# A change to a kernel

A Trainium2 kernel in raw Bass. Each change is traced through the code before it is run; then its result is given, and at the end why.

## The inputs

From the reference program:

~~~python
D_MODEL = 1024
BATCH = 1
SEQ = 1024
DEPTH = 1
CONV_CH = D_MODEL // 2
CONV_WIDTH = 31
DA_HEADS = 4
DA_HEAD_DIM = 64
DA_V_DIM = 2 * DA_HEAD_DIM
ATTN_W = DA_HEADS * DA_V_DIM
N_BRANCH = 2
COL_CONV = 2 * CONV_CH
COL_Q = DA_HEADS * 2 * DA_HEAD_DIM
COL_K = DA_HEADS * 2 * DA_HEAD_DIM
COL_V = ATTN_W
COL_GATE = N_BRANCH * D_MODEL
IN_COLS = COL_CONV + COL_Q + COL_K + COL_V + COL_GATE
N_GROUPS = 4
EXPERTS_PER_GROUP = 8
N_EXPERTS = N_GROUPS * EXPERTS_PER_GROUP
TOP_K_IN_GROUP = 2
D_EXPERT = D_MODEL // 2
Q_BLOCK = 128
ROW_BLOCK = 128
EPS = 1e-6
HEAD_DIM = 64
RWKV_HEADS = 4
RWKV_N = 64
RWKV_W = RWKV_HEADS * RWKV_N
RWKV_DECAY_RANK = 64
RWKV_AAA_RANK = 64
RWKV_GATE_RANK = 128
RWKV_LN_EPS = 64e-5
MLSTM_HEADS = 4
MLSTM_DV = 64
MLSTM_DK = 32
MLSTM_W = MLSTM_HEADS * MLSTM_DV
MLSTM_CONV = 4
MLSTM_CHUNK = 64
GATE_SOFTCAP = 15.0
SWA_Q_HEADS = 4
SWA_KV_HEADS = 2
SWA_WINDOW = 128
SWA_W = SWA_Q_HEADS * HEAD_DIM
SWA_KV_W = SWA_KV_HEADS * HEAD_DIM
FOX_HEADS = 4
def setup_inputs(seed=0):
    out = dict(first_inputs(seed))
    for name, value in second_inputs(seed + 1).items():
        if name != "x":
            out[name + "_2"] = value
    return out
def setup_inputs(seed=0):
    import zlib
    import numpy as np
    out = dict(_drawn_inputs(seed))
    spreads = {}
    factors = {'lambda_q1': 3.038,
     'b_router_group': 3.118,
     'b_router_expert': 3.335,
     'rwkv_w_up_2': 4.029,
     'rwkv_ln_b_2': 6.377,
     'mlstm_conv_b_2': 4.361,
     'mlstm_b_i_2': 8.0,
     'swa_sinks_2': 42.885,
     'ffn_conv_b_2': 5.223}
    for name, (base, spread) in spreads.items():
        noise = np.random.default_rng([zlib.crc32(name.encode()), seed]).standard_normal(out[name].shape)
        drawn = base * np.exp(spread * noise) if base else spread * noise
        out[name] = jnp.asarray(drawn.astype(out[name].dtype))
    for name, factor in factors.items():
        out[name] = (out[name] * factor).astype(out[name].dtype)
    return out
~~~

## The kernel

This version passes the check below. Parts that the changes do not touch are left out, as marked.

~~~python
import math
from contextlib import ExitStack
import numpy as np
import concourse.bass as bass
from concourse import mybir
F32 = mybir.dt.float32
F32R = mybir.dt.float32r
I32 = mybir.dt.int32
U32 = mybir.dt.uint32
ACT = mybir.ActivationFunctionType
ALU = mybir.AluOpType
AX = mybir.AxisListType.X
P = 128
S = 1024
D = 1024
NT = S // P
KT = D // P
HALF = 512
# ... lines 19 to 27 left out
FT = DE // P
ROWS = 2 * S + EXPERTS * P
BLOCKS = ROWS // P
COL_QKV, COL_GATE = 1024, 2560
RW = 256
CHUNK = 32
ML0, SW0, FX0, N_IN = 1024, 1800, 2312, 3084
WINDOW = 128
DFF = 2816
# ... lines 37 to 70 left out
        off = 0
# ... lines 72 to 97 left out
        self.ps = ctx.enter_context(nc.psum_tensor("banks", [P, 8, HALF], F32))
# ... lines 99 to 108 left out
        self.ident_r, self.causal_r, self.causal_t_r = (self.sb(self.ctx, f"{name}_r", [P, P], F32R) for name in ("ident", "causal", "causal_t"))
    def sem(self, name):
        self.sems.append(self.nc.alloc_semaphore(name))
        return self.sems[-1]
# ... lines 113 to 116 left out
    def sb(self, scope, name, shape, dt=F32, side=None):
        return scope.enter_context(self.nc.sbuf_tensor(name, shape, dt, side=side))
    def dram(self, name, shape, dt=F32):
        return self.nc.dram_tensor(name, shape, dt).ap()
    def const(self, name):
        table, a, b = CONST_PLACES[name]
        return self.tables[table][:, a:b]
    def vec(self, name, j=0, n=1):
        tile, row, _ = self.vplaces[name]
# ... lines 126 to 133 left out
    turned, lam_landed, lam_dot, lam_exp = K.sem("rows_turned"), K.sem("lam_landed"), K.sem("lam_dot"), K.sem("lam_exp")
    loads = 0
    with ExitStack() as scope, nc.Block() as block:
        rows = K.sb(scope, "vector_rows", [P, tiles, P])
# ... lines 138 to 141 left out
        sources = []
# ... lines 143 to 154 left out
        def _(sp):
            sp.dma_start(K.tables["shape_consts"][:], A["shape_consts"]).then_inc(const_landed, 16)
            for j, name in enumerate(("lambda_q1", "lambda_q2", "lambda_k1", "lambda_k2")):
                sp.dma_start(lam4[:, j, :], A[name].to_broadcast([P, HD])).then_inc(lam_landed, 16)
            sp.wait_ge(zeroed, 1)
            for dst, src in sources:
                sp.dma_start(dst, src).then_inc(landed, 16)
        @block.tensor
        def _(pe):
            pe.wait_ge(const_landed, 16)
            pe.wait_ge(landed, 16 * len(sources))
            for t in range(tiles):
                mm = nc.tensor.transpose(K.ps[:, 0, t * P:(t + 1) * P], rows[:, t, :], K.const("ident"))
            mm.then_inc(turned, 1)
# ... lines 169 to 195 left out
def norm_and_turn(K, tag, x, gain, hi, lo, room, landed=None, keep=None):
    nc = K.nc
    squared, meaned, rooted, rated, begun = (K.sem(f"{tag}_{n}") for n in ("squared", "meaned", "rooted", "rated", "begun"))
    scaled, turned, gained, rounded = (K.sem(f"{tag}_{n}") for n in ("scaled", "turned", "gained", "rounded"))
# ... lines 200 to 204 left out
        whole = room.rearrange("p (b k n) -> p b k n", b=2, k=KT)
# ... lines 206 to 208 left out
            def _(sp):
                sp.dma_start(keep.rearrange("(t p) d -> p t d", p=P), x[:]).then_inc(x_kept, 16)
                sp.wait_ge(x_kept, 16)
# ... lines 212 to 274 left out
def project_columns(K, tag, weight, h_hi, h_lo, units, slabs, gates=None, vector=None, stores=None, beside=None):
    nc = K.nc
    stores = stores or {}
    U, C = len(units), KT * len(slabs)
# ... lines 279 to 398 left out
        def _(pool):
            for n, m in enumerate(sizes):
                pool.wait_ge(rounded, n + 1)
                nc.gpsimd.tensor_tensor(w_lo[:, n % 2, 0:m], w[:, n % 2, 0:m], w_hi[:, n % 2, 0:m].bitcast(F32), ALU.subtract) \
                    .then_inc(split, 1)
# ... lines 404 to 424 left out
    def tokens(tile, lead=0):
        return lambda h: tile[:, lead + h * HALF:lead + (h + 1) * HALF]
# ... lines 427 to 447 left out
    summed, centred, squared, varied, rooted, ready = (K.sem(f"cn_{n}") for n in
        ("summed", "centred", "squared", "varied", "rooted", "ready"))
# ... lines 450 to 492 left out
def group_norm_and_turn(K, tag, src, groups, gain, dst, gate=None):
# ... lines 494 to 496 left out
    squared, summed, meaned, rooted, scaled, turned, kept = (K.sem(f"{tag}_{n}") for n in
        ("squared", "summed", "meaned", "rooted", "scaled", "turned", "kept"))
# ... lines 499 to 504 left out
        def _(act):
            with act.Fori(0, NT // 2) as i:
                for b in range(2):
                    act.wait_ge(summed, i * 2 + (b + 1))
                    nc.scalar.activation(sq[:, b, :], src[:, i * 2 + b, :], ACT.Square).then_inc(squared, 1)
            act.wait_ge(meaned, 1)
            nc.scalar.activation(rstd[:], ss[:], ACT.Sqrt).then_inc(rooted, 1)
# ... lines 512 to 560 left out
def part_rows(K, tag, jobs, slots=None):
# ... lines 562 to 568 left out
        def _(act):
            for n, (src, _, _) in enumerate(jobs):
                if n >= count:
                    act.wait_ge(stored[n % count], 32 * (n // count))
                nc.scalar.activation(hi[0:src.shape[0], n % count, :], src, ACT.Copy).then_inc(rounded, 1)
        @block.vector
        def _(dve):
            for n, (src, _, _) in enumerate(jobs):
                m = src.shape[0]
                dve.wait_ge(rounded, n + 1)
                nc.vector.tensor_tensor(lo[0:m, n % count, :], src, hi[0:m, n % count, :].bitcast(F32), ALU.subtract).then_inc(split, 1)
        @block.sync
        def _(sp):
            for n, (src, to_hi, to_lo) in enumerate(jobs):
                sp.wait_ge(split, n + 1)
                sp.dma_start(to_hi, hi[0:src.shape[0], n % count, :].bitcast(F32)).then_inc(stored[n % count], 16)
                sp.dma_start(to_lo, lo[0:src.shape[0], n % count, :].bitcast(F32)).then_inc(stored[n % count], 16)
            for b in range(count):
                sp.wait_ge(stored[b], 32 * len(range(b, len(jobs), count)))
CHUNKS = [(half, j, max(half * HALF, j * P), (half + 1) * HALF - max(half * HALF, j * P))
          for half in range(2) for j in range(4 * (half + 1))]
def soft_attention(K, tag, q_tiles, k_tiles, values, v_col, dv, o, o_col, paired, exps_room, turned_room, decay=None):
# ... lines 591 to 601 left out
    hi_made, lo_made, filled, scored, peaked, exped, combined, turned, kept, weighed, finished = (K.sem(f"{tag}_{n}") for n in
        ("hi_made", "lo_made", "filled", "scored", "peaked", "exped", "combined", "turned", "kept", "weighed", "finished"))
# ... lines 604 to 625 left out
            def _(pool):
                pool.wait_ge(filled, 1)
                for i in range(pairs):
                    for x in range(2):
                        if i:
                            pool.wait_ge(scored, 2 * (NT * i - 1) + x + 1)
                        pool.dma_start(k2[(1 - x) * HD:(1 - x) * HD + 2, x, :], decay[2 * i + x]).then_inc(decay_landed, 16)
# ... lines 633 to 758 left out
            def finish(u):
                i, t = units[u]
                dve.wait_ge(weighed, u + 1)
                place = o[:, t, o_col + i * outs * dv:o_col + (i + 1) * outs * dv]
                nc.vector.tensor_tensor(place.rearrange("p (x n) -> p x n", x=outs), out_bank(u).rearrange("p (x n) -> p x n", x=outs),
                                        share[:, 0:outs, t].unsqueeze(2).to_broadcast([P, outs, dv]), ALU.mult).then_inc(finished, 1)
# ... lines 765 to 889 left out
    meaned, rooted, scaled, turned, kept, routed, biased = (K.sem(f"r_{n}") for n in
        ("meaned", "rooted", "scaled", "turned", "kept", "routed", "biased"))
# ... lines 892 to 979 left out
        self.K = K
# ... lines 981 to 984 left out
    def load(self, sp, name, e, slots, free=None, split=None):
# ... lines 986 to 1001 left out
        def _(dve):
            nc.vector.memset(nothing[:], 0.0).then_inc(zeroed, 1)
        @block.sync
        def _(sp):
            sp.wait_ge(zeroed, 1)
            width = nothing.shape[1]
            sp.dma_start(results[sure * P:ROWS].rearrange("(p b) (c d) -> p (b c) d", p=P, d=width),
                         nothing[:].unsqueeze(1).to_broadcast([P, (BLOCKS - sure) * D // width, width])).then_inc(cleared, 16)
# ... lines 1010 to 1012 left out
    exped, peaked, chosen, counted, placed, zeroed, cleared, scattered = (K.sem(f"c_{n}") for n in
        ("exped", "peaked", "chosen", "counted", "placed", "zeroed", "cleared", "scattered"))
    with ExitStack() as scope, nc.Block() as block:
        sb = lambda name, shape, dt=F32: K.sb(scope, f"c_{name}", shape, dt)
# ... lines 1017 to 1028 left out
        tokens, zeros = sb("tokens", [P, NT], I32), sb("zeros", [P, BLOCKS], I32)
# ... lines 1030 to 1116 left out
        def _(sp):
            sp.wait_ge(owned, 1)
            first, second = (experts.expert(sp, expert_of_block, n) for n in range(2))
            experts.load(sp, "w_gate_e", first, range(4))
            experts.load(sp, "w_up_e", first, range(4, 8))
            experts.load(sp, "w_gate_e", second, range(8, 12))
        @block.scalar
        def _(act):
            act.wait_ge(peaked, 1)
            nc.scalar.activation(gexp[:], gexp[:], ACT.Exp).then_inc(exped, 1)
            act.wait_ge(peaked, 2)
            nc.scalar.activation(gap[:], gap[:], ACT.Exp).then_inc(exped, 1)
# ... lines 1129 to 1131 left out
            nc.tensor.matmul(K.ps[:, 0, 0:NT * EXPERTS], K.const("before"), both[:].rearrange("p t e -> p (t e)"),
                             start=True, stop=False, skip_group_check=True)
# ... lines 1134 to 1155 left out
    turned, x_rounded, x_kept, w_rounded, w_split, consumed = (K.sem(f"e_{n}") for n in
        ("turned", "x_rounded", "x_kept", "w_rounded", "w_split", "consumed"))
    silued, gated, mid_turned, mid_rounded, mid_kept, y_kept = (K.sem(f"e_{n}") for n in
        ("silued", "gated", "mid_turned", "mid_rounded", "mid_kept", "y_kept"))
# ... lines 1160 to 1224 left out
                    last = nc.tensor.transpose(x_banks[:, k, :], xb[:, b, k * P:(k + 1) * P], K.const("ident"))
# ... lines 1226 to 1244 left out
                    last = nc.tensor.transpose(mid_bank[:, k * P:(k + 1) * P], mid[:, k * P:(k + 1) * P], K.const("ident"))
# ... lines 1246 to 1268 left out
                last = nc.tensor.transpose(x_banks[:, k, :], xb[:, 0, k * P:(k + 1) * P], K.const("ident"))
# ... lines 1270 to 1372 left out
            def step(i, b):
                n = i * 2 + b
                for j in range(12):
                    if j == 3:
                        gate_up(n + 1, stream(i, b, 0)[0])
                    if j == 5:
                        split_mid(n + 1)
                    if j == 11:
                        split_x(n + 2, b)
                    split_w(*stream(i, b, j))
# ... lines 1383 to 1410 left out
        def _(act):
            square_rows(K, "a", act, x, junk, added, 0)
        @block.gpsimd
        def _(pool):
            for t in range(NT):
                for c in range(2):
                    pool.indirect_dma_start(y[:, t, c, :], None, results,
                                            bass.IndirectOffsetOnAxis(ap=dest[:, 2 * t + c:2 * t + c + 1], axis=0)) \
                        .then_inc(gathered[t // 2], 16)
# ... lines 1420 to 1432 left out
    turned, kept, staged = K.sem(f"{tag}_turned"), K.sem(f"{tag}_kept"), K.sem(f"{tag}_staged")
# ... lines 1434 to 1436 left out
        def _(dve):
            with dve.Fori(0, NT // 2) as i:
                for b in range(2):
                    dve.wait_ge(turned, i * 2 + (b + 1))
                    nc.vector.tensor_copy(stage[:, b, :], src[:, i * 2 + b, :]).then_inc(staged, 1)
# ... lines 1442 to 1462 left out
    begun = K.sem(f"{tag}_squaring")
# ... lines 1464 to 1468 left out
def project_and_add(K, tag, srcT, depth, weight, gain_row, x, y, src, out, squares=False):
# ... lines 1470 to 1697 left out
def prepare_mixers(K, Z, R):
    nc, A = K.nc, K.A
    CAP, DK = 15.0, 32
    filtered, silued, saved = (K.sem(f"q_{n}") for n in ("filtered", "silued", "saved"))
    const_landed = K.sem("q_const_landed")
    landed, biased, capped, decayed, logged, summed, turned, rows_saved, spread, revealed, spread_kept = (K.sem(f"q_{n}") for n in
        ("landed", "biased", "capped", "decayed", "logged", "summed", "turned", "rows_saved", "spread", "revealed", "spread_kept"))
    with ExitStack() as scope, nc.Block() as block:
        sb = lambda name, shape: K.sb(scope, f"q_{name}", shape)
# ... lines 1707 to 1740 left out
                mm = nc.tensor.transpose(K.ps[:, 1, 4 * i:4 * i + 4], keys[:, 0, i * P:(i + 1) * P], K.const("ident")[0:4, 0:4])
# ... lines 1742 to 1788 left out
def window_attention(K, tag, q_rows, k_rows, v, v_col, o, o_col):
    nc = K.nc
    dk, DV, N = HD, 64, 2 * NT
    loaded = [K.sem(f"{tag}_loaded{x}") for x in range(2)]
    scored, peaked, exped, rated, turned, turned_kept, weighed, stored = (K.sem(f"{tag}_{n}") for n in
        ("scored", "peaked", "exped", "rated", "turned", "turned_kept", "weighed", "stored"))
    begun, rows_filled = K.sem(f"{tag}_begun"), K.sem(f"{tag}_rows_filled")
    with ExitStack() as scope, nc.Block() as block:
# ... lines 1797 to 1814 left out
        def _(sp):
            with sp.Fori(0, 2) as i:
                for x in range(2):
                    row = sp.snap((i * 2 + x) * dk)
                    sp.wait_ge(weighed, i * N + (NT * x + 1))
                    sp.dma_start(qh[0:dk, x, :], q_rows[bass.ds(row, dk), :]).then_inc(loaded[x], 16)
                    sp.dma_start(kh[0:dk, x, :], k_rows[bass.ds(row, dk), :]).then_inc(loaded[x], 16)
# ... lines 1822 to 1840 left out
                        mm = nc.tensor.transpose(turn_bank(n)[:, j * P:(j + 1) * P], p[:, s, j * P:(j + 1) * P], K.const("ident"))
# ... lines 1842 to 1885 left out
        def _(act):
# ... lines 1887 to 1890 left out
            with act.Fori(0, 2) as i:
# ... lines 1892 to 1904 left out
                def finish(n):
                    x, t, _, _, s = place(n)
                    act.wait_ge(rated, i * N + (n + 1))
                    act.wait_ge(weighed, i * N + (n + NT + 2))
                    act.sem_inc(begun, 1)
                    nc.scalar.activation(o[:, t, bass.ds(i * (2 * DV) + (x * DV + o_col), DV)], out_bank(n), ACT.Copy,
                                         scale=share[:, s:s + 1]).then_inc(stored, 1)
# ... lines 1912 to 1919 left out
def mlstm_attention(K, tag, R, values, v_col, o, o_col):
    nc = K.nc
    HM, DK, DV = 4, 32, 64
# ... lines 1923 to 1925 left out
    filled, staged, scored, exped, mixed, weighed, rated, stored, fetching, begun = (K.sem(f"{tag}_{n}") for n in
# ... lines 1927 to 1941 left out
    with ExitStack() as scope, nc.Block() as block:
# ... lines 1943 to 1952 left out
        def _(pool):
            pool.wait_ge(filled, 1)
            with pool.Fori(0, HM // 2) as i:
                for x in range(2):
# ... lines 1957 to 1959 left out
                    for n, (q_part, k_part) in enumerate((("hi", "hi"), ("lo", "hi"), ("hi", "lo"), ("lo", "lo"))):
                        rows = slice(n * DK, (n + 1) * DK)
# ... lines 1962 to 1995 left out
            def step(i, x, more):
                scores(i, x, 1)
                weigh(i, x, 0)
                if more:
                    scores(*following(i, x), 0)
                weigh(i, x, 1)
# ... lines 2002 to 2004 left out
        def _(act):
# ... lines 2006 to 2012 left out
            def finish(i, x, half):
                for t in range(4 * half, 4 * half + 4):
                    act.wait_ge(rated, i * 16 + (8 * x + t + 1))
                    act.sem_inc(begun, 1)
                    nc.scalar.activation(o[:, t, bass.ds((i * 2 + x) * DV + o_col, DV)], K.ps[:, 6 + t % 2, 0:DV], ACT.Copy,
                                         scale=share[:, t % 2:t % 2 + 1]).then_inc(stored, 1)
            def step(i, x, more):
                exps(i, x, 1)
                finish(i, x, 0)
                if more:
                    exps(*following(i, x), 0)
                finish(i, x, 1)
# ... lines 2025 to 2049 left out
            def step(i, x, more):
                mix(i, x, 1)
                rate(i, x, 0)
                if more:
                    mix(*following(i, x), 0)
                rate(i, x, 1)
            mix(0, 0, 0)
            each_head(dve, step)
def mixer_columns(Z, D):
# ... lines 2059 to 2066 left out
    def leaving(name, col, count, scale=1.0, func=ACT.Copy):
# ... lines 2068 to 2080 left out
    for t in range(NT):
        tokens = slice(t * P, (t + 1) * P)
# ... lines 2083 to 2085 left out
class RwkvGates:
    ORDER = (6, 7, 2, 3, 0, 1, 4, 5)
    def __init__(self, K, scope, z, zm, W, scratch):
        self.K, self.z, self.zm, self.W, self.scratch = K, z, zm, W, scratch
# ... lines 2090 to 2092 left out
        self.scored, self.cut, self.m_saved, self.m_loaded, self.solved, self.t_saved = (K.sem(f"rm_{n}") for n in
            ("scored", "cut", "m_saved", "m_loaded", "solved", "t_saved"))
        self.up, self.g_up = K.sb(scope, "rg_up", [P, RW]), K.sb(scope, "rg_g_up", [P, RW])
        self.rows = K.sb(scope, "rm_rows", [P, CHUNK, CHUNK])
# ... lines 2097 to 2102 left out
    def on_tensor(self, pe, u):
        K, nc, zm = self.K, self.K.nc, self.zm
# ... lines 2105 to 2113 left out
        if u == 3:
            pe.wait_ge(self.loaded, 48)
            pe.wait_ge(self.squashed, 2)
            low_rank(slice(0, 64)).then_inc(self.projected, 1)
        if u == 5:
            pe.wait_ge(self.gated, 2)
            low_rank(slice(64, P)).then_inc(self.projected, 1)
        if u == 7:
            pe.wait_ge(self.squares, 1)
            pe.wait_ge(self.gated, 4)
            pair_sums().then_inc(self.summed, 1)
        if u == 12:
            pe.wait_ge(self.squares, 2)
            pe.wait_ge(self.rooted, 1)
            pair_sums().then_inc(self.summed, 1)
        if u == 15:
            pe.wait_ge(self.spent, 1)
            each_bank(lambda j: self.g_up[:, j * P:(j + 1) * P], lambda j, tokens: zm[:, 7, tokens]).then_inc(self.projected, 1)
        if u in (17, 18):
            for t in range(4 * (u - 17), 4 * (u - 17) + 4):
# ... lines 2134 to 2137 left out
                for h in range(4):
                    rows = slice(64 * (h % 2), 64 * (h % 2) + 64)
                    tokens = slice(t * P, (t + 1) * P)
                    bank = 4 + 2 * (t % 2) + h % 2
                    mm = nc.tensor.matmul(K.ps[:, bank, (h // 2) * P:(h // 2 + 1) * P], self.W["kk"][rows, h // 2, tokens],
                                          self.W["b"][rows, h // 2, tokens], start=True, stop=True)
                mm.then_inc(self.scored, 1)
    def leave_banks(self, pe):
        pe.wait_ge(self.cut, NT)
    def on_scalar(self, act, n):
        K, nc, zm, A = self.K, self.K.nc, self.zm, self.K.A
# ... lines 2149 to 2155 left out
        if n == 2:
            act.wait_ge(self.mixed, 2)
            nc.scalar.activation(zm[0:64, 6, :], zm[0:64, 6, :], ACT.Tanh).then_inc(self.squashed, 1)
            nc.scalar.activation(zm[:, 7, :], zm[:, 7, :], ACT.Sigmoid).then_inc(self.squashed, 1)
# ... lines 2160 to 2166 left out
        if n == 8:
            act.wait_ge(self.summed, 1)
# ... lines 2169 to 2172 left out
        if n == 13:
            act.wait_ge(self.summed, 2)
            nc.scalar.activation(self.tmp, self.c, ACT.Exp, scale=-1.0).then_inc(self.exped, 1)
            act.drain()
            nc.scalar.activation(self.c, self.c, ACT.Exp).then_inc(self.exped, 1)
        if n == 16:
            act.wait_ge(self.projected, 3)
            act.wait_ge(self.spent, 1)
            for j in range(2):
                nc.scalar.activation(self.W["g"][:, j, :], self.banks()[:, j, :], ACT.Copy).then_inc(self.gated, 1)
        if n == 21:
            act.wait_ge(self.cut, NT)
            for q in range(4):
                for half in range(2):
                    tokens = slice(q * CHUNK, (q + 1) * CHUNK)
                    act.dma_start(self.scratch["minus"].rearrange("(c u) t s -> c t u s", c=4)[q, :, 16 * half:16 * half + 16, :],
                                  self.c[tokens, half, HALF:].rearrange("t (u s) -> t u s", s=CHUNK)).then_inc(self.m_saved, 16)
        if n == 22:
            act.wait_ge(self.m_saved, 16 * 8)
            act.dma_start(self.rows[:], self.scratch["minus"]).then_inc(self.m_loaded, 16)
        if n == 34:
            act.wait_ge(self.solved, 1)
            act.dma_start(self.scratch["inverse"], self.inverse()).then_inc(self.t_saved, 16)
        if n == 35:
            act.wait_ge(self.t_saved, 16)
    def inverse(self):
        return self.c[:, 1, :].rearrange("p (u t) -> p u t", t=CHUNK)
    def on_vector(self, dve, kept):
        K, nc, z, zm, W = self.K, self.K.nc, self.z, self.zm, self.W
        ts, tt, stt = nc.vector.tensor_scalar, nc.vector.tensor_tensor, nc.vector.scalar_tensor_tensor
        tmp, a, c, lw = self.tmp, self.a, self.c, self.lw
        r, k, v, kk, within = zm[:, 0:2, :], zm[:, 2:4, :], zm[:, 4:6, :], W["kk"], zm[:, 6, :]
        def mix(place):
# ... lines 2206 to 2210 left out
            for j in range(tile, tile + 2):
                stt(zm[:, j, :], zm[:, j, :], K.vec("rwkv_mu_2", j), z[:, j, 1:S + 1], ALU.mult, ALU.add).then_inc(self.mixed, 1)
# ... lines 2213 to 2219 left out
        tt(tmp, kk[:], kk[:], ALU.mult).then_inc(self.squares, 1)
# ... lines 2221 to 2246 left out
        tt(a, kk[:], a, ALU.mult)
        dve.wait_ge(self.exped, 3)
        dve.drain()
        tt(a, a, tmp, ALU.mult)
        tt(kk[:], kk[:], lw, ALU.mult)
        tt(k, k, tmp, ALU.mult)
        tt(r, r, c, ALU.mult)
# ... lines 2254 to 2262 stand in the diff
            masked = c[:, t % 2, 0:HALF].rearrange("p (h n) -> p h n", h=4)
            dve.wait_ge(self.scored, t + 1)
            for e in range(2):
                scores = K.ps[:, 4 + 2 * (t % 2) + e, 0:2 * P].rearrange("p (j n) -> p j n", j=2)
                stt(masked[:, e::2, :], scores, -1.0, below, ALU.mult, ALU.mult)
            dve.drain()
            nc.vector.tensor_reduce(self.minus(t), masked.rearrange("p h (c s) -> p h s c", s=CHUNK), AX, ALU.add).then_inc(self.cut, 1)
    def on_vector_last(self, dve):
        nc, rows, inv = self.K.nc, self.rows, self.inverse()
        prod = self.c[:, 0, :].rearrange("p (u t) -> p u t", t=CHUNK)
# ... lines 2273 to 2275 left out
        nc.vector.memset(self.c[:, 1, 0::CHUNK + 1], 1.0)
        for t in range(1, CHUNK):
            dve.drain()
            nc.vector.tensor_tensor(prod[:, 0:t, 0:t], rows[:, t, 0:t].unsqueeze(1).to_broadcast([P, t, t]),
                                    inv[:, 0:t, 0:t], ALU.mult)
            dve.drain()
            nc.vector.tensor_reduce(inv[:, 0:t, t], prod[:, 0:t, 0:t], AX, ALU.add)
        dve.drain()
        dve.sem_inc(self.solved, 1)
# ... lines 2285 to 2487 stand in the diff
    summed, centred, squared, meaned, rooted = (K.sem(f"rf_{n}") for n in ("summed", "centred", "squared", "meaned", "rooted"))
    with ExitStack() as scope, nc.Block() as block:
        sq = K.sb(scope, "rf_sq", [P, 2, S])
        var = K.sb(scope, "rf_var", [P, 2, S])
        def banks(n):
            return K.ps[:, n:n + 4, :].rearrange("p (j h) n -> p j (h n)", j=2)
        @block.tensor
        def _(pe):
            for n, src in enumerate((y, sq)):
                if n:
                    pe.wait_ge(squared, 1)
                for j in range(2):
                    for h in range(2):
                        mm = nc.tensor.matmul(K.ps[:, 4 * n + 2 * j + h, :], K.const("pair"), src[:, j, h * HALF:(h + 1) * HALF],
                                              start=True, stop=True)
                mm.then_inc(summed, 1)
        @block.vector
        def _(dve):
            stt = nc.vector.scalar_tensor_tensor
            dve.wait_ge(summed, 1)
            stt(y[:], banks(0), -1.0 / 64, y[:], ALU.mult, ALU.add).then_inc(centred, 1)
            dve.wait_ge(summed, 2)
# ... lines 2510 to 2522 left out
        def _(act):
            act.wait_ge(centred, 1)
            nc.scalar.activation(sq[:], y[:], ACT.Square).then_inc(squared, 1)
            act.wait_ge(meaned, 1)
            nc.scalar.activation(var[:], var[:], ACT.Sqrt).then_inc(rooted, 1)
def first_block(K, x, x_landed):
    x_dram = K.A["x"].rearrange("o s d -> (o s) d")
    rows, results = K.dram("expert_rows", (S, D)), K.dram("expert_results", (ROWS, D))
    table = K.dram("expert_table", (ROWS, 1), I32)
    flat = x[:].rearrange("p t d -> p (t d)")
    with ExitStack() as right, ExitStack() as scope:
        h_hi, h_lo = (K.sb(right, f"h1_{part}", [P, KT, S], F32R, side="right") for part in ("hi", "lo"))
        conv = K.sb(scope, "conv", [P, CT, S])
        nothing, cleared = K.sb(scope, "nothing", [P, 256]), K.sem("e_cleared")
        with ExitStack() as inner:
            whole = K.sb(inner, "n1_whole", [P, 2 * D])
# ... lines 2539 to 2569 left out
def mixers(K, h_hi, h_lo, h_scope, y_scope):
    nc = K.nc
    both = ("hi", "lo")
    R = {name: K.dram(name, (RW, S)) for name in ("fox_q", "fox_k", "swa_q", "swa_k", "mlstm_o")}
    R["values"], R["band"] = K.dram("mixer_values", (S, 3 * RW)), K.dram("window_band", (4, 3 * P))
    mlstm = {f"{r}_{part}": K.dram(f"mlstm_{r}_{part}", (P, S)) for r in "qk" for part in both}
    decay, mlstm["rise"] = K.dram("fox_decay", (4, 2, S)), K.dram("mlstm_rise", (4, 2, S))
    scratch = {n: K.dram(f"rwkv_{n}", (P, CHUNK, CHUNK)) for n in ("minus", "inverse")}
    targets = {name: [[(R[name][j * P:(j + 1) * P], slice(0, P))] for j in range(2)] for name in ("fox_q", "fox_k", "swa_q", "mlstm_o")}
    targets["swa_k"] = [[(R["swa_k"][(2 * g + r) * HD:(2 * g + r + 1) * HD], slice(g * HD, (g + 1) * HD)) for g in range(2) for r in range(2)]]
    targets["values"] = R["values"]
    with ExitStack() as scope:
        sb = lambda name, shape: K.sb(scope, name, shape)
        Z = {"mlstm": sb("z_mlstm", [P, 2, 3 + S]), "gates": sb("z_gates", [4, 3, S])}
        K.tables["rwkv_consts"] = sb("rwkv_table", [P, K.A["rwkv_consts"].shape[1]])
# ... lines 2585 to 2591 stand in the diff
                def _(dve):
                    nc.vector.memset(z[:, :, 0:1], 0.0)
                    nc.vector.memset(Z["mlstm"][:, :, 0:3], 0.0)
                @block.sync
                def _(sp):
                    sp.dma_start(K.tables["rwkv_consts"][:], K.A["rwkv_consts"]).then_inc(table_landed, 16)
                    sp.wait_ge(table_landed, 16)
            units, slabs, stores = mixer_columns(Z, targets)
            with ExitStack() as shadow:
                beside = RwkvGates(K, shadow, z, zm, W, scratch)
# ... lines 2602 to 2604 left out
            yT = K.sb(y_scope, "yT", [P, KT, S], side="right")
            rwkv_chunks(K, zm, W, scratch, zm[:, 6:8, :])
# ... lines 2607 to 2637 left out
def build(nc, A, out):
    with ExitStack() as ctx:
        K = Kernel(nc, A, out, ctx)
        K.place_vectors()
        x_kept, x_mixed = K.dram("x_kept", (S, D)), K.dram("x_mixed", (S, D))
        h_scope, y_scope = ctx.enter_context(ExitStack()), ctx.enter_context(ExitStack())
        with ExitStack() as scope:
# ... lines 2645 to 2649 left out
            whole = K.sb(scope, "n3_whole", [P, 2 * D])
# ... lines 2651 to 2670 left out
def kernel(**inputs):
# ... lines 2672 to 2677 left out
    for name, a in given.items():
        arrays[f"in_{name}_dram"] = a
        A[name] = nc.dram_tensor(f"in_{name}_dram", a.shape, mybir.dt.from_np(a.dtype), kind="ExternalInput").ap()
# ... lines 2681 to 2684 left out
~~~

## The check

Each version is built for the chip and then run in the instruction-level simulator with its race detector on. The run must end, and the outputs must be finite and agree with the reference within bounds. A version can fail by a data race, a semaphore race, a deadlock, NaN or inf, wrong values, a read of memory that it has not written, or a refusal by the build. The simulator fills memory that was never written with NaN and refuses most reads of bytes that still belong to an earlier tile.

## Change 1, to the kernel above

~~~diff
--- before.py
+++ after.py
@@ -2254,9 +2254,7 @@
         dve.drain()
         dve.wait_ge(self.summed, 2)
         tt(W["bonus"], self.banks(), v, ALU.mult).then_inc(self.spent, 1)
-        for half in range(2):
-            nc.vector.tensor_copy(W["whole"][:].rearrange("p (j e) n -> p e j n", e=2)[:, half],
-                                  c[64 * half:64 * half + 64, :, CHUNK - 1::CHUNK])
+        nc.vector.tensor_copy(W["whole"][:], c[:, :, CHUNK - 1::CHUNK])
         dve.drain()
         below = K.const("chunk_below").unsqueeze(1).to_broadcast([P, 2, P])
         for t in range(NT):
@@ -2285,203 +2283,206 @@
 def rwkv_chunks(K, zm, W, scratch, y):
     nc = K.nc
     H, N = 4, 64
-    (staged, shifted, turned, tokens_kept, scored, masked, crossed, x_kept, solved, uw_kept, moved, queried, h_kept, g_kept, q_kept,
-     stepped, s_kept, y_ready, y_kept, begun, summed, own_kept, cleared, solve_loaded) = (K.sem(f"rs_{n}") for n in
-        ("staged", "shifted", "turned", "tokens_kept", "scored", "masked", "crossed", "x_kept", "solved", "uw_kept", "moved", "queried",
-         "h_kept", "g_kept", "q_kept", "stepped", "s_kept", "y_ready", "y_kept", "begun", "summed", "own_kept", "cleared", "solve_loaded"))
+    (turned, tokens_kept, scored, masked, crossed, x_kept, solved, uw_kept, queried, q_kept, moved, low_kept, high_kept, summed,
+     own_kept, stepped, s_kept, spread, y_ready, y_kept, cleared, solve_loaded) = (K.sem(f"rs_{n}") for n in
+        ("turned", "tokens_kept", "scored", "masked", "crossed", "x_kept", "solved", "uw_kept", "queried", "q_kept", "moved", "low_kept",
+         "high_kept", "summed", "own_kept", "stepped", "s_kept", "spread", "y_ready", "y_kept", "cleared", "solve_loaded"))
     with ExitStack() as scope, nc.Block() as block:
         sb = lambda name, shape: K.sb(scope, f"rs_{name}", shape)
-        feat = [sb(f"feat{x}", [N, 5, H, P]) for x in range(2)]
         solve = sb("solve", [P, H * NT, P])
-        inv = [sb(f"inv{x}", [P, H, P]) for x in range(2)]
         bk = sb("bk", [P, 2, H, N])
         vt = sb("vt", [P, H, N])
         xk = sb("xk", [P, H, 2 * N])
         uw = sb("uw", [P, H, 2 * N])
-        m2, n1, n2 = sb("m2", [P, H, P]), sb("n1", [P, H, P]), sb("n2", [P, H, P])
-        grow = [sb(f"grow{x}", [N, 4, H, N]) for x in range(2)]
-        add = [sb(f"add{x}", [N, 4, H, N]) for x in range(2)]
-        q = [sb(f"q{x}", [N, H, P]) for x in range(2)]
-        own = [W["spare"][0:N, x, 0:H * P].rearrange("p (h n) -> p h n", h=H) for x in range(2)]
-        state = sb("state", [N, 2, H, N])
-        sources = (W["b"], zm[:, 2:4, :], zm[:, 4:6, :], W["kk"], zm[:, 0:2, :])
-        COPIES = len(sources)
+        m2, n12 = sb("m2", [P, H, P]), sb("n12", [P, 2, H, P])
+        grow = sb("grow", [P, 2, 4, 2, P])
+        add = sb("add", [P, 2, 4, 2, N])
+        q = sb("q", [P, 2, 2, P])
+        own = sb("own", [P, 2, 2, P])
+        state, diagonal = sb("state", [P, 2, 2, N]), sb("diagonal", [P, 2, 2, P])
+        kept_plus, grown = sb("kept_plus", [P, 2, N]), sb("grown", [P, 2, N])
+        b, k, v, kk, r = W["b"], zm[:, 2:4, :], zm[:, 4:6, :], W["kk"], zm[:, 0:2, :]
+        def side(e):
+            return slice(64 * e, 64 * e + 64)
+        def tokens(t):
+            return slice(t * P, (t + 1) * P)
+        def chunk_rows(g):
+            return slice(g * CHUNK, (g + 1) * CHUNK)
         def heads(bank, n):
             return K.ps[:, bank, 0:H * n].rearrange("p (h n) -> p h n", h=H)
-        def chunk_rows(g):
-            return slice(g * CHUNK, (g + 1) * CHUNK)
-        def each_tile(eng, step):
-            step(0, 0, False, True)
-            with eng.Fori(0, NT // 2 - 1) as i:
-                for x in range(2):
-                    step(i * 2 + (x + 1), 1 - x, True, True)
-            step(NT - 1, 1, True, False)
+        def pair(bank, n, off=0):
+            return K.ps[:, bank, off:off + 2 * n].rearrange("p (j n) -> p j n", j=2)
+        def moves(what, e):
+            return K.ps[side(e), 0:4, what * P:(what + 1) * P].rearrange("p g (j n) -> p g j n", j=2)
         @block.sync
         def _(sp):
             sp.wait_ge(cleared, 1)
-            for q in range(4):
-                sp.dma_start(solve[q * CHUNK:(q + 1) * CHUNK, :, q * CHUNK:(q + 1) * CHUNK],
-                             scratch["inverse"].rearrange("(c u) t s -> c t u s", c=4)[q]).then_inc(solve_loaded, 16)
+            for c in range(4):
+                sp.dma_start(solve[chunk_rows(c), :, chunk_rows(c)],
+                             scratch["inverse"].rearrange("(c u) t s -> c t u s", c=4)[c]).then_inc(solve_loaded, 16)
             sp.wait_ge(solve_loaded, 64)
-        @block.gpsimd
-        def _(pool):
-            pool.wait_ge(solve_loaded, 64)
-            with pool.Fori(0, NT // 2) as i:
-                for x in range(2):
-                    t = i * 2 + x
-                    pool.wait_ge(summed, t + 1)
-                    pool.wait_ge(q_kept, t + 1)
-                    pool.sem_inc(begun, 1)
-                    for s, src in enumerate(sources):
-                        nc.gpsimd.tensor_copy(feat[x][:, s, 0::2, :], src[0:64, :, bass.ds(t * P, P)]).then_inc(staged, 1)
-                    nc.gpsimd.tensor_copy(inv[x][:], solve[:, bass.ds(t * H, H), :]).then_inc(staged, 1)
         @block.tensor
         def _(pe):
             mm = nc.tensor.matmul
-            pe.sem_inc(summed, 2)
-            def by_token(t, x):
-                b, k, v, kk, r = (feat[x][:, s] for s in range(5))
-                pe.wait_ge(staged, t * (COPIES + 1) + (COPIES + 1))
-                pe.wait_ge(shifted, t * COPIES + COPIES)
-                pe.wait_ge(g_kept, t + 1)
-                pe.wait_ge(h_kept, t + 1)
-                pe.sem_inc(begun, 1)
+            def by_token(t):
+                pe.wait_ge(low_kept, 2 * t)
+                pe.wait_ge(high_kept, 2 * t)
                 for n, src in enumerate((b, k, v, kk)):
-                    for h in range(H):
-                        last = nc.tensor.transpose(K.ps[:, n // 2, (n % 2) * RW + h * N:(n % 2) * RW + (h + 1) * N],
-                                                   src[:, h, :], K.const("ident")[0:N, 0:N])
+                    for j in range(2):
+                        last = nc.tensor.transpose(K.ps[:, n // 2, (n % 2) * RW + j * P:(n % 2) * RW + (j + 1) * P],
+                                                   src[:, j, tokens(t)], K.const("ident"))
                 last.then_inc(turned, 1)
-                pe.wait_ge(q_kept, t + 2)
-                pe.sem_inc(begun, 1)
+                pe.wait_ge(q_kept, t)
+                pe.wait_ge(own_kept, t)
                 for n, (left, right) in enumerate(((k, kk), (b, r), (k, r))):
-                    for h in range(H):
-                        last = mm(heads(2 + n, P)[:, h], left[:, h, :], right[:, h, :], start=True, stop=True)
-                    last.then_inc(scored, 1)
-            def cross(t, x):
-                pe.wait_ge(masked, t * 3 + 1)
-                pe.wait_ge(tokens_kept, t * 3 + 3)
-                pe.wait_ge(own_kept, t + 1)
+                    bank, off = (4, 0) if n == 0 else (2, (n - 1) * 2 * P)
+                    for j in range(2):
+                        for e in range(2):
+                            last = mm(pair(bank + e, P, off)[:, j], left[side(e), j, tokens(t)], right[side(e), j, tokens(t)],
+                                      start=True, stop=True)
+                    if n != 1:
+                        last.then_inc(scored, 1)
+            def cross(t):
+                pe.wait_ge(tokens_kept, 3 * t + 3)
+                pe.wait_ge(masked, 4 * t + 2)
                 for h in range(H):
-                    last = mm(heads(5, N)[:, h], m2[:, h, :], vt[:, h, :], start=True, stop=True)
+                    last = mm(heads(0, N)[:, h], m2[:, h, :], vt[:, h, :], start=True, stop=True)
                 last.then_inc(crossed, 1)
-            def solve_chunks(t, x):
+            def solve_chunks(t):
+                if t == 0:
+                    pe.wait_ge(solve_loaded, 64)
                 pe.wait_ge(x_kept, t + 1)
                 for h in range(H):
-                    last = mm(heads(1, 2 * N)[:, h], inv[x][:, h, :], xk[:, h, :], start=True, stop=True)
+                    last = mm(heads(1, 2 * N)[:, h], solve[:, t * H + h, :], xk[:, h, :], start=True, stop=True)
                 last.then_inc(solved, 1)
-            def move(t, x):
-                pe.wait_ge(masked, t * 3 + 3)
+            def move(t):
+                pe.wait_ge(masked, 4 * t + 4)
                 pe.wait_ge(uw_kept, t + 1)
-                for h in range(H):
-                    last = mm(heads(4, P)[0:N, h], uw[:, h, N:2 * N], n1[:, h, :], start=True, stop=True)
+                for j in range(2):
+                    for e in range(2):
+                        last = mm(pair(4, P)[side(e), j], uw[:, 2 * j + e, N:2 * N], n12[:, 0, 2 * j + e, :], start=True, stop=True)
                 last.then_inc(queried, 1)
-                for g in range(4):
-                    for h in range(H):
-                        last = mm(heads(g, N)[0:N, h], uw[chunk_rows(g), h, N:2 * N], bk[chunk_rows(g), 0, h, :], start=True, stop=True)
-                for g in range(4):
-                    for h in range(H):
-                        out = K.ps[0:N, g, RW + h * N:RW + (h + 1) * N]
-                        mm(out, bk[chunk_rows(g), 0, h, :], uw[chunk_rows(g), h, 0:N], start=True, stop=False)
-                        last = mm(out, bk[chunk_rows(g), 1, h, :], vt[chunk_rows(g), h, :], start=False, stop=True)
+                for j in range(2):
+                    for e in range(2):
+                        for g in range(4):
+                            rows, h = chunk_rows(g), 2 * j + e
+                            mm(moves(0, e)[:, g, j], uw[rows, h, N:2 * N], bk[rows, 0, h, :], start=True, stop=True)
+                for j in range(2):
+                    for n, (left, right) in enumerate(((bk[:, 0], uw[:, :, 0:N]), (bk[:, 1], vt))):
+                        for e in range(2):
+                            for g in range(4):
+                                rows, h = chunk_rows(g), 2 * j + e
+                                last = mm(moves(1, e)[:, g, j], left[rows, h, :], right[rows, h, :], start=(n == 0), stop=(n == 1))
                 last.then_inc(moved, 1)
-            def sum_own(t, x):
-                for h in range(H):
-                    mm(heads(5, P)[0:N, h], vt[:, h, :], n2[:, h, :], start=True, stop=False)
-                    last = mm(heads(5, P)[0:N, h], uw[:, h, 0:N], n1[:, h, :], start=False, stop=True)
+            def sum_own(t):
+                for j in range(2):
+                    for n, left in enumerate((vt, uw[:, :, 0:N])):
+                        for e in range(2):
+                            last = mm(pair(5, P)[side(e), j], left[:, 2 * j + e, :], n12[:, 1 - n, 2 * j + e, :],
+                                      start=(n == 0), stop=(n == 1))
                 last.then_inc(summed, 1)
-            def state_step(t, x, g):
+            def state_step(t, g):
+                n = 4 * t + g
+                pe.wait_ge(s_kept, n + 1)
+                for j in range(2):
+                    last = mm(pair(7, N)[:, j], grow[:, t % 2, g, j, :], state[:, n % 2, j, :], start=True, stop=True)
+                last.then_inc(stepped, 1)
+                pe.wait_ge(spread, 2 * n + 2)
                 if g == 0:
-                    pe.wait_ge(q_kept, t + 3)
-                    pe.wait_ge(g_kept, t + 2)
-                    pe.wait_ge(h_kept, t + 2)
-                    pe.wait_ge(y_kept, t * 2 + 2)
-                pe.wait_ge(s_kept, t * 4 + (g + 1))
-                pe.sem_inc(begun, 1)
-                for h in range(H):
-                    mm(heads(7, N)[0:N, h], grow[x][:, g, h, :], state[:, g % 2, h, :], start=True, stop=False)
-                    last = mm(heads(7, N)[0:N, h], K.const("ident")[0:N, 0:N], add[x][:, g, h, :], start=False, stop=True)
-                last.then_inc(stepped, 1)
-                for h in range(H):
-                    last = mm(heads(6, P)[0:N, h, chunk_rows(g)], state[:, g % 2, h, :], q[x][:, h, chunk_rows(g)],
-                              start=True, stop=True)
+                    pe.wait_ge(q_kept, t + 1)
+                    pe.wait_ge(y_kept, t)
+                for j in range(2):
+                    last = mm(pair(6, P)[:, j, chunk_rows(g)], diagonal[:, n % 2, j, :], q[:, t % 2, j, chunk_rows(g)], start=True, stop=True)
                 if g == 3:
                     last.then_inc(y_ready, 1)
-            def step(t, x, before, _):
+            for t in range(NT + 1):
                 for g, prepare in enumerate((by_token, cross, solve_chunks, move)):
-                    prepare(t, x)
-                    if before:
-                        state_step(t - 1, 1 - x, g)
-                sum_own(t, x)
-            each_tile(pe, step)
-            for g in range(4):
-                state_step(NT - 1, 1, g)
+                    if t < NT:
+                        prepare(t)
+                    if t:
+                        state_step(t - 1, g)
+                if t < NT:
+                    sum_own(t)
         @block.scalar
         def _(act):
-            act.sem_inc(own_kept, 1)
-            def step(t, x, _, __):
-                act.wait_ge(turned, t + 1)
-                nc.scalar.activation(bk[:], K.ps[:, 0, :].rearrange("p (s h n) -> p s h n", s=2, h=H), ACT.Copy).then_inc(tokens_kept, 1)
-                nc.scalar.activation(vt[:], K.ps[:, 1, 0:RW].rearrange("p (h n) -> p h n", h=H), ACT.Copy).then_inc(tokens_kept, 1)
-                nc.scalar.activation(xk[:, :, N:2 * N], K.ps[:, 1, RW:2 * RW].rearrange("p (h n) -> p h n", h=H),
-                                     ACT.Copy).then_inc(tokens_kept, 1)
-                act.wait_ge(crossed, t + 1)
-                nc.scalar.activation(xk[:, :, 0:N], heads(5, N), ACT.Copy).then_inc(x_kept, 1)
-                act.wait_ge(solved, t + 1)
-                nc.scalar.activation(uw[:], heads(1, 2 * N), ACT.Copy, scale=-1.0).then_inc(uw_kept, 1)
-                act.wait_ge(summed, t + 3)
-                nc.scalar.activation(own[x], heads(5, P)[0:N], ACT.Copy).then_inc(own_kept, 1)
-            each_tile(act, step)
+            copy = lambda out, src, scale=1.0: nc.scalar.activation(out, src, ACT.Copy, scale=scale)
+            def spread_state(n):
+                act.wait_ge(s_kept, n + 1)
+                for e in range(2):
+                    copy(diagonal[side(e), n % 2, :, side(e)], state[side(e), n % 2]).then_inc(spread, 1)
+            act.wait_ge(cleared, 1)
+            spread_state(0)
+            for t in range(NT + 1):
+                n = 4 * (t - 1)
+                if t < NT:
+                    act.wait_ge(turned, t + 1)
+                    copy(bk[:], K.ps[:, 0, :].rearrange("p (s h n) -> p s h n", s=2, h=H)).then_inc(tokens_kept, 1)
+                    copy(vt[:], K.ps[:, 1, 0:RW].rearrange("p (h n) -> p h n", h=H)).then_inc(tokens_kept, 1)
+                    copy(xk[:, :, N:2 * N], K.ps[:, 1, RW:2 * RW].rearrange("p (h n) -> p h n", h=H)).then_inc(tokens_kept, 1)
+                if t:
+                    spread_state(n + 1)
+                if t < NT:
+                    act.wait_ge(crossed, t + 1)
+                    copy(xk[:, :, 0:N], heads(0, N)).then_inc(x_kept, 1)
+                if t:
+                    spread_state(n + 2)
+                if t < NT:
+                    act.wait_ge(solved, t + 1)
+                    copy(uw[:], heads(1, 2 * N), -1.0).then_inc(uw_kept, 1)
+                if t:
+                    spread_state(n + 3)
+                if t < NT:
+                    act.wait_ge(moved, t + 1)
+                    copy(grow[side(1), t % 2, :, :, side(1)], moves(0, 1)).then_inc(high_kept, 1)
+                    copy(add[side(1), t % 2], moves(1, 1)).then_inc(high_kept, 1)
+                if t and t < NT:
+                    spread_state(n + 4)
+                if t < NT:
+                    act.wait_ge(summed, t + 1)
+                    copy(own[:, t % 2], pair(5, P)).then_inc(own_kept, 1)
         @block.vector
         def _(dve):
             tt = nc.vector.tensor_tensor
+            nc.vector.memset(state[:, 0], 0.0).then_inc(s_kept, 1)
+            nc.vector.memset(grow[:], 0.0)
+            nc.vector.memset(diagonal[:], 0.0)
             nc.vector.memset(solve[:], 0.0).then_inc(cleared, 1)
-            dve.sem_inc(y_kept, 2)
-            dve.sem_inc(q_kept, 2)
-            dve.sem_inc(g_kept, 1)
-            dve.sem_inc(h_kept, 1)
-            nc.vector.memset(state[:, 0], 0.0).then_inc(s_kept, 1)
-            above = K.const("chunk_above").unsqueeze(1).to_broadcast([P, H, P])
-            upto = K.const("chunk_upto").unsqueeze(1).to_broadcast([P, H, P])
-            def shift(t, x):
-                dve.wait_ge(summed, t + 1)
-                dve.sem_inc(begun, 1)
-                for s, src in enumerate(sources):
-                    nc.vector.tensor_copy(feat[x][:, s, 1::2, :], src[64:P, :, bass.ds(t * P, P)]).then_inc(shifted, 1)
+            above = K.const("chunk_above").unsqueeze(1).to_broadcast([P, 2, P])
+            upto = K.const("chunk_upto").unsqueeze(1).unsqueeze(1).to_broadcast([P, 2, 2, P])
             def keep_state(t, g):
-                dve.wait_ge(stepped, t * 4 + (g + 1))
-                dve.sem_inc(begun, 1)
-                tt(state[:, (g + 1) % 2], heads(7, N)[0:N],
-                   W["whole"][:, :, bass.ds(t * 4 + g, 1)].to_broadcast([N, H, N]), ALU.mult).then_inc(s_kept, 1)
-            def finish(t, x):
-                dve.wait_ge(own_kept, t + 2)
-                dve.wait_ge(y_ready, t + 1)
-                dve.sem_inc(begun, 1)
-                for half in range(2):
-                    tt(y[64 * half:64 * half + 64, :, bass.ds(t * P, P)], own[x][:, half::2, :], heads(6, P)[0:N, half::2],
-                       ALU.add).then_inc(y_kept, 1)
-            def step(t, x, before, after):
-                for n, (dst, mask) in enumerate(((m2, above), (n1, upto), (n2, upto))):
-                    dve.wait_ge(scored, t * 3 + (n + 1))
-                    tt(dst[:], heads(2 + n, P), mask, ALU.mult).then_inc(masked, 1)
-                if before:
+                n = 4 * t + g
+                if g == 0:
+                    dve.wait_ge(low_kept, 2 * t + 2)
+                    dve.wait_ge(high_kept, 2 * t + 2)
+                tt(kept_plus[:], state[:, n % 2], add[:, t % 2, g], ALU.add)
+                dve.wait_ge(stepped, n + 1)
+                dve.drain()
+                tt(grown[:], pair(7, N), kept_plus[:], ALU.add)
+                dve.drain()
+                tt(state[:, (n + 1) % 2], grown[:], W["whole"][:, :, n:n + 1].to_broadcast([P, 2, N]), ALU.mult).then_inc(s_kept, 1)
+                dve.drain()
+            for t in range(NT + 1):
+                if t < NT:
+                    dve.wait_ge(scored, 2 * t + 1)
+                    for e in range(2):
+                        tt(m2[:, e::2, :], pair(4 + e, P), above, ALU.mult).then_inc(masked, 1)
+                    dve.wait_ge(scored, 2 * t + 2)
+                    for e in range(2):
+                        tt(n12[:, :, e::2, :], K.ps[:, 2 + e, :].rearrange("p (s j n) -> p s j n", s=2, j=2), upto, ALU.mult).then_inc(masked, 1)
+                if t:
                     for g in range(3):
                         keep_state(t - 1, g)
-                if after:
-                    shift(t + 1, 1 - x)
-                dve.wait_ge(queried, t + 1)
-                tt(q[x][:], heads(4, P)[0:N], feat[x][:, 4], ALU.add).then_inc(q_kept, 1)
-                dve.wait_ge(moved, t + 1)
-                tt(grow[x][:], K.ps[0:N, 0:4, 0:RW].rearrange("p g (h n) -> p g h n", h=H),
-                   K.const("ident")[0:N, 0:N].unsqueeze(1).unsqueeze(1).to_broadcast([N, 4, H, N]), ALU.add).then_inc(g_kept, 1)
-                nc.vector.tensor_copy(add[x][:], K.ps[0:N, 0:4, RW:2 * RW].rearrange("p g (h n) -> p g h n", h=H)).then_inc(h_kept, 1)
-                if before:
+                if t < NT:
+                    dve.wait_ge(queried, t + 1)
+                    tt(q[:, t % 2], pair(4, P), r[:, :, tokens(t)], ALU.add).then_inc(q_kept, 1)
+                    dve.wait_ge(moved, t + 1)
+                    nc.vector.tensor_copy(grow[side(0), t % 2, :, :, side(0)], moves(0, 0)).then_inc(low_kept, 1)
+                    nc.vector.tensor_copy(add[side(0), t % 2], moves(1, 0)).then_inc(low_kept, 1)
+                if t:
                     keep_state(t - 1, 3)
-                    finish(t - 1, 1 - x)
-            shift(0, 0)
-            each_tile(dve, step)
-            for g in range(4):
-                keep_state(NT - 1, g)
-            finish(NT - 1, 1)
+                    dve.wait_ge(own_kept, t)
+                    dve.wait_ge(y_ready, t)
+                    tt(y[:, :, tokens(t - 1)], own[:, (t - 1) % 2], pair(6, P), ALU.add).then_inc(y_kept, 1)
 def rwkv_finish(K, y, W, out):
     nc = K.nc
     eps = 64e-5
@@ -2585,7 +2586,7 @@
         with ExitStack() as inner:
             z = Z["rwkv"] = K.sb(inner, "z_rwkv", [P, 8, 1 + S])
             zm = K.sb(inner, "rwkv_zm", [P, 8, S])
-            W = {"kk": K.sb(inner, "rwkv_kk", [P, 2, S]), "whole": K.sb(inner, "rwkv_whole", [64, 4, S // CHUNK])}
+            W = {"kk": K.sb(inner, "rwkv_kk", [P, 2, S]), "whole": K.sb(inner, "rwkv_whole", [P, 2, S // CHUNK])}
             table_landed = K.sem("rwkv_table_landed")
             with nc.Block() as block:
                 @block.vector
~~~

### Trace

1. The hunks in order.
   - `on_vector`: `W["whole"]` is now filled by one copy `c[:, :, CHUNK-1::CHUNK]`.
   - `rwkv_chunks` names: `staged`, `shifted`, `begun`, `g_kept`, `h_kept` go; `low_kept`, `high_kept`, `spread` come.
   - Buffers: `feat` and `inv` go; `grow`, `add`, `q`, `own`, `state`, `diagonal` hold head pairs on 128 partitions, with new `n12`, `kept_plus`, `grown`.
   - The gpsimd block goes.
   - Tensor: loops unrolled in Python; banks 0-7 reassigned.
   - Scalar: also spreads the state and copies the upper half of `moves`.
   - Vector: memsets `grow` and `diagonal`, copies the lower half, and steps the state in three operations.
   - `mixers`: `whole` becomes `[P, 2, S // CHUNK]`.

2. Shapes of `whole`. `c` is indexed `c[tokens, half, HALF:]` elsewhere, with `tokens` running over four slices of `CHUNK` rows, so it is [128, 2, 1024]. The slice gives [128, 2, 32], equal to the new tile. The use `W["whole"][:, :, n:n + 1]` has n up to 31. This fits.

3. Is the algebra kept? Before, `grow` carried the identity and `add` went through an identity matmul. Now `kept_plus = state + add`, `grown = pair(7) + kept_plus`, then a multiply by `whole`. With `grow` block-diagonal per head pair this is the same sum. The off-diagonal blocks need zeros: `memset(grow[:], 0.0)` and `memset(diagonal[:], 0.0)` supply them, and the copies write only `[side(e), ..., side(e)]`. Scalar waits `cleared` 1, which the later `solve` memset on the same strict-FIFO queue raises. No byte is read unwritten.

4. PSUM accumulation. `moves(1, e)` runs j outermost, then n = 0 with start, n = 1 without. In bank g, the j = 1 start comes after j = 0's group has ended. The two e values are on different quadrants, and the Trainium skill's PSUM page states that zero regions are per bank and quadrant. `sum_own` has the same nesting. Both close.

5. Row tiles into one bank. Scores with `left[side(e)]` go to `bank + e`, so row tiles 0 and 64 use different banks. The state moves use rows `chunk_rows(g)` into bank g alone. No two row tiles share a bank at once.

6. Two engines in one bank. After `moved`, Scalar reads `moves(·, 1)` on partitions 64-127 and Vector reads `moves(·, 0)` on 0-63 of banks 0-3. The PSUM page says different quadrants of one bank run clean. PE rewrites them in `by_token` only after `low_kept` and `high_kept` reach 2t.

7. Remaining bank reuse. Bank 0: `cross` waits `tokens_kept` 3t+3. Bank 1: `solve_chunks` waits `x_kept`. Bank 4: `move` waits `masked` 4t+4, and the next `by_token` waits `q_kept`. Bank 5: `by_token` waits `own_kept` t. Bank 6: g = 0 waits `y_kept` t. Bank 7: each step waits `s_kept` n+1. All are closed.

8. Deadlock, a middle trip t = 1. PE `by_token(1)` needs low/high 2, given at trip 0. `state_step(0,0)` needs `s_kept` 1 and `spread` 2, from `spread_state(0)`. Vector keeps g = 0 after the masks; Scalar does `spread_state(1)` after the token copies. `cross`, g = 1, `solve_chunks`, g = 2, `move`, g = 3 follow, and each is preceded on Scalar by its spread 1, 2, 3. `spread_state(4)` follows `keep_state(0,3)`. At t = 8 Scalar does spreads 29, 30, 31. No cycle appears.

9. Buffer reuse. `state[(n+1)%2]` is overwritten after `stepped` n+1; PE passed `spread` 2n before that matmul, so Scalar had read the older state. `diagonal[n%2]` is rewritten after `s_kept` n+3, which follows PE's y matmul of n. `own`, `q` and `add` parities are covered by `y_kept` and the PE order before `moved`.

10. Who orders PE's read of `grow` after Scalar's write? The read is `mm(pair(7, N)[:, j], grow[:, t % 2, g, j, :], ...)` after only `pe.wait_ge(s_kept, n + 1)`. The Scalar write is `copy(grow[side(1), t % 2, :, :, side(1)], moves(0, 1)).then_inc(high_kept, 1)`. For t = 0, `state_step(0,0)` is issued in trip 1 after `by_token(1)`, which waits `high_kept` 2. The same holds up to t = 6, where `by_token(7)` waits 14.

11. The last tile, t = 7. In trip 8 the guard `if t < NT` skips `by_token`, so no PE wait for `high_kept` 16 exists. `state_step(7,0)` has n = 28 and waits `s_kept` 29. That value comes from `keep_state(6,3)` on Vector, which has g = 3 and therefore no `high_kept` wait; it needs `stepped` 28, from PE's `state_step(6,3)`.

12. Could `state_step(6,3)` carry the order? Its `spread` wait is 2·27+2 = 56, satisfied by `spread_state(27)`. Scalar issues that in trip 7 (n = 24, n+3) before `act.wait_ge(moved, t + 1)` and the `grow` copy. It also sits after the step matmul. It gives no order.

13. Could `state_step(7,0)`'s own `spread` wait of 58 help? `spread_state(28)` does follow the `grow` copy on Scalar, but PE waits for it after the two `pair(7, N)` matmuls have been issued. `sum_own(7)` waits for nothing from Scalar. Vector's wait for `high_kept` 16 is in `keep_state(7,0)`, after `s_kept` 29 was raised.

14. The lower half: Vector's `low_kept` copies of tile 7 precede `keep_state(6,3)` on its own queue, so `s_kept` 29 covers them. `add` is read only by Vector, which does wait `high_kept` 16. So the gap is exactly PE reading `grow[64:128, 1, 0, ...]` against Scalar writing it, after `moved` 8, with no chain between.

15. Weighing. Operands, shapes, banks and the wait cycle hold. Space falls, as `feat` and `inv` leave. On probable timing Scalar's copy finishes before Vector raises `s_kept` 29, so values may be right, but no semaphore orders the pair. The missing order is independent of schedule, and a race detector is expected to report it at the final tile: a data race is forecast.

Verdict before the run: it fails with a data race (chance of passing: 10 in 100).

### Result

The version failed with a data race.

~~~text
RaceCondition: Single-core race (core 0)
READ(rs_grow) without proper synchronization with prior op WRITE(rs_grow) which is Activation instruction #1217, but this READ is only synchronized with Activation instructions through #1216.
Prior Instruction I-10944 : ACT Activation wait:S[rs_moved]>=8 out=[dt.float32@rs_grow_set+132160:[[2048, 64], [128, 8], [1, 64]]] in=[dt.float32@banks_set+262144:[[4096, 64], [512, 4], [1, 128]], 0, 1, 0] func=ActivationFunctionType.Copy  update:S[rs_high_kept]++1
Current Instruction I-10732 :  PE Matmult wait:S[rs_s_kept]>=29 out=[dt.float32@banks_set+3584:[[4096, 128], [1, 64]]] in=[dt.float32@rs_state_set:[[256, 128], [1, 64]], dt.float32@rs_grow_set+1024:[[2048, 128], [1, 128]]] start_tensor_calc=True stop_tensor_calc=True tile_size=(128, 128) tile_position=(0, 0) 
~~~

## Trying a fix

Steps 10 to 14 found it: I-10944 is Scalar's upper-half `grow` copy of tile 7, after `rs_moved` 8; I-10732 is `state_step(7,0)`'s matmul, behind `rs_s_kept` 29 alone. PE must wait for `high_kept` 16 first; `state_step` itself is the place, since trip 8 has no `by_token`.

~~~diff
--- before.py
+++ after.py
@@ -2384,4 +2384,6 @@
             def state_step(t, g):
                 n = 4 * t + g
+                if g == 0:
+                    pe.wait_ge(high_kept, 2 * t + 2)
                 pe.wait_ge(s_kept, n + 1)
                 for j in range(2):
~~~

For tile 7 the wait is for 16, the count after Scalar's two copies behind `moved` 8; neither copy needs `state_step(7,0)`, so no cycle arises. For tiles 0 to 6 `by_token` has already waited for the same count. The lower half stays ordered through `s_kept` 29. No bytes are added. The remaining risk is a fault that this race hid in the final trip, or in values compared only after a complete run. Chance of passing: 88 in 100.

The patched version passed the check.

The run confirms the wait: the check passes, final tile and values included; the patched version was not run on a chip. It cures the fault and undoes nothing of the change. At tile 7 it also holds the first matmul behind Scalar's `add` copy, which the tensor engine does not read: 15 would cover `grow` alone. For tiles 0 to 6 it repeats `by_token`'s wait. The printed code shows no further place to mend.

## Why change 1 failed

The rule, from the Trainium skill's architecture page, is that engines run in parallel and synchronize only through semaphores. Before the change, `pe.wait_ge(g_kept, t + 2)` at `g == 0` stood in every tile's `state_step`, the last included; the change left that order to the next tile's preparation. A chip could therefore read the old slot there, giving a wrong state for the last tile; this was not run.

The trace in hindsight. The forecast of a data race at the final tile was right. Steps 11 to 13 decided it: the skipped `by_token`, the `s_kept` value that carries no `high_kept`, and the `spread` wait placed after the matmuls. The message's "only synchronized with Activation instructions through #1216" agrees with step 12: Scalar's copies just before the write are likely those of `spread_state(27)`, though the message does not name #1216. Step 14's limit to g = 0 holds, because `keep_state(7,0)` waits `high_kept` 16 before it raises `s_kept` 30. Step 15's remark on probable timing is a guess that no run shows. The patched version's pass supports steps 4 and 7 to 9, and the order in step 6, in the simulator only.

To carry over. When a software-pipelined loop relies on the next trip's preparation to wait for a buffer, check the last trip, where that preparation is skipped, and trace whether the consumer's remaining waits follow every engine that writes the buffer.
